# A change to a kernel

A Trainium2 kernel in raw Bass. Each change is traced through the code before it is run; then its result is given, and at the end why.

## The inputs

From the reference program:

~~~python
D_MODEL = 1024
BATCH = 1
SEQ = 512
DEPTH = 2
CTX_LEN = 256
GRID_W = 64
EPS = 1e-6
FOURIER_GROUPS = 4
FOURIER_GD = 64
FOURIER_W = FOURIER_GROUPS * FOURIER_GD
ATT_HEADS = 8
ATT_KV_HEADS = 2
ATT_GROUP = ATT_HEADS // ATT_KV_HEADS
HEAD_DIM = 64
ATT_W = ATT_HEADS * HEAD_DIM
ATT_KV_W = ATT_KV_HEADS * HEAD_DIM
HG_HEADS = 4
HG_DK = 64
HG_DV = 64
HG_W = HG_HEADS * HG_DK
MIX_W = FOURIER_W + ATT_W + HG_W
OFF_FOURIER = 0
OFF_Q = OFF_FOURIER + FOURIER_W
OFF_K = OFF_Q + ATT_W
OFF_V = OFF_K + ATT_KV_W
OFF_FF = OFF_V + ATT_KV_W
OFF_FB = OFF_FF + HG_W
OFF_I = OFF_FB + HG_W
OFF_HQ = OFF_I + HG_W
OFF_G = OFF_HQ + HG_W
PROJ_W = OFF_G + HG_W
D_FF = -(-8 * D_MODEL // (3 * 256)) * 256
ROPE_THETA = 10000.0
Q_BLOCK = 128
HG_CHUNK = 64
N_EVEN = (DEPTH + 1) // 2
N_ODD = DEPTH // 2
D_FF_2 = 2816
NORM_EPS = 1e-6
ATTN_HEADS = 8
ATTN_WIDTH = ATTN_HEADS * HEAD_DIM
ROT_DIM = HEAD_DIM // 4
ROPE_THETA_2 = 500000.0
MOBA_BLOCK = 256
MOBA_TOPK = 3
MOBA_Q_CHUNK = 32
def setup_inputs(seed=0):
    out = dict(first_inputs(seed))
    for name, value in second_inputs(seed + 1).items():
        if name != "x":
            out[name + "_2"] = value
    return out
def setup_inputs(seed=0):
    import zlib
    import numpy as np
    out = dict(_drawn_inputs(seed))
    spreads = {}
    factors = {'q_norm': 8.0,
     'k_norm': 8.0,
     'hg_norm': 4.688,
     'lru_gate_a_b_2': 39.458,
     'lru_gate_x_b_2': 8.0}
    for name, (base, spread) in spreads.items():
        noise = np.random.default_rng([zlib.crc32(name.encode()), seed]).standard_normal(out[name].shape)
        drawn = base * np.exp(spread * noise) if base else spread * noise
        out[name] = __import__('jax').numpy.asarray(drawn.astype(out[name].dtype))
    for name, factor in factors.items():
        out[name] = (out[name] * factor).astype(out[name].dtype)
    return out
~~~

## The kernel

This version passes the check below. Parts that the changes do not touch are left out, as marked.

~~~python
from contextlib import ExitStack
import numpy as np
import concourse.bass as bass
from concourse import mybir
F32 = mybir.dt.float32
F32R = mybir.dt.float32r
U8 = mybir.dt.uint8
ALU = mybir.AluOpType
ACT = mybir.ActivationFunctionType
AX_X = mybir.AxisListType.X
P = 128
D = 1024
NC = D // P
SEQ, CTX = 512, 256
TOK = SEQ + CTX
BANK = 512
DEPTH = 2
HD = 64
DFF = 2816
GROUPS = [8, 8, 6]
PANEL = NC * 2 * P
EPS = 1e-6
MOD = 6 * NC
SH_A, SC_A, G_A, SH_F, SC_F, G_F = (NC * j for j in range(6))
UF, UQ, UK, UV, UFF, UFB, UI, UHQ, UG, UN = 0, 2, 6, 7, 8, 10, 12, 14, 16, 18
LEVELS = 7
SCALE = HD ** -0.5
NEG = -1e30
# ... lines 29 to 38 left out
COL, NCOL = column_map()
class Ticket:
    def __init__(self, sem, c, k=0, i=None):
        self.sem, self.c, self.k, self.i = sem, c, k, i
    def value(self):
        return self.i * self.k + self.c if self.k else self.c
    def at(self, step):
        return Ticket(self.sem, self.c + self.k * step)
class Carry:
    def __init__(self, book):
        self.t, self.stamp = [], None
        book.carries.append(self)
        self.book = book
    def set(self, *t):
        self.t, self.stamp = list(t), self.book.loop
    def add(self, *t):
        if self.stamp is not self.book.loop:
            self.t = []
        self.t, self.stamp = self.t + list(t), self.book.loop
# ... lines 58 to 71 stand in the diff
        final = {c: list(c.t) for c in self.carries if c.stamp is loop}
        for c, t, stamp in before:
# ... lines 74 to 86 stand in the diff
            for e in self.engines:
                e.flush()
        self.loop = None
        for c in self.carries:
            if c.stamp is loop:
# ... lines 92 to 98 stand in the diff
        self.book, self.e, self.sem, self.n, self.known, self.near = book, engine, sem, 0, {}, {}
        self.pending = []
        book.engines.append(self)
    def do(self, op, *args, inc=True, sem=None, **kw):
        if not self.book.dry:
            self.flush(op.__name__ in ("activation", "copy_predicated"))
            ins = op(*args, **kw)
            if sem is not None:
                ins.then_inc(sem, 1)
            elif inc:
                ins.then_inc(self.sem, 1)
        if sem is not None or not inc:
            return None
        self.n += 1
# ... lines 113 to 119 stand in the diff
        for t in tickets:
            if t is None:
                continue
            seen = self.near.get(t.sem) if t.k else self.known.get(t.sem)
            if t.k and (seen is None or seen[0] is not self.book.loop or seen[1] < t.c) or \
                    not t.k and (seen is None or seen < t.c):
                self.pending.append(t)
                if t.k:
                    self.near[t.sem] = (self.book.loop, t.c)
                else:
                    self.known[t.sem] = t.c
    def flush(self, fence=False):
        for t in self.pending:
            self.e.wait_ge(t.sem, t.value())
        if fence and any(t.k for t in self.pending):
            self.e.nop(nofuse=True)
        self.pending = []
    def take(self, carry):
        loop = self.book.loop
        if loop is None or carry.stamp is loop:
            self.wait(*carry.t)
        elif self.book.dry:
            loop["guards"].append((self, carry))
        elif carry in loop["final"]:
            self.wait(*[Ticket(t.sem, t.c - loop["per"][t.sem], loop["per"][t.sem], loop["i"])
                        if t.sem in loop["per"] else t for t in loop["final"][carry]])
        else:
# ... lines 147 to 157 stand in the diff
            return scope.enter_context(nc.sbuf_tensor(name, shape, dt))
        def semaphore(name):
            return stack.enter_context(nc.semaphore(name))
        book = Book(nc)
        T = Engine(book, nc.tensor, semaphore("tensor_done"))
        A = Engine(book, nc.scalar, semaphore("scalar_done"))
        V = Engine(book, nc.vector, semaphore("vector_done"))
        G = Engine(book, nc.gpsimd, semaphore("gpsimd_done"))
        SP = nc.sync
# ... lines 167 to 173 stand in the diff
        WL = [sb(f"WL{s}", [P, NC, 2 * P], F32R) for s in range(2)]
        C = sb("C", [P, NCOL])
# ... lines 176 to 186 stand in the diff
        def load(eng, *pairs):
            sem = semaphore(f"load_{loads[0]}")
            loads[0] += 1
            eng.flush()
            for dst, src in pairs:
                eng.e.dma_start(dst, src).then_inc(sem, 16)
            return Ticket(sem, 16 * len(pairs))
        def col(name, j=0, n=1):
            return C[:, ds(COL[name] + j, n)]
        def everyone(*engines):
            return [Ticket(e.sem, e.n) for e in (engines or (T, A, V, G))]
        for s in range(2):
            SP.dma_start(raw[:, s, :], panels[s]).then_inc(raw_in[s], 16)
        with nc.sync.Fori(1, n_panels // 2) as i:
            for s in range(2):
                SP.wait_ge(low_done, i * 2 + (s - 1))
# ... lines 203 to 208 stand in the diff
        def split(offset=0):
            n = split_n[0] + offset
            loop = book.loop
            k, i = (1, loop["i"]) if loop else (0, None)
            s = n % 2
            A.wait(Ticket(raw_in[s], 16 * (n // 2 + 1), 16 * k, i))
            A.take(used[s])
            A.do(ac.activation, WH[s].rearrange("p k n -> p (k n)"), raw[:, s, :], ACT.Copy, sem=high_done)
# ... lines 217 to 223 stand in the diff
            k2, i = (2, loop["i"]) if loop else (0, None)
            if not last:
# ... lines 226 to 231 stand in the diff
                    T.take(bank[2 + j])
                for k in range(nk):
                    T.wait(*ready(k))
                    for q, (w, x) in enumerate(((WH, XH), (WH, XL), (WL, XH))):
# ... lines 236 to 238 left out
                        if ctx:
                            t = T.do(te.matmul, PS[:, 2 + j, 0:CTX], lhsT, x[:, k, SEQ:TOK], start=st, stop=sp,
                                     inc=sp)
                bank[j].set(t)
                if ctx:
                    bank[2 + j].set(t)
# ... lines 245 to 251 stand in the diff
                    panel(u, nk, rhs, ready, ctx, epilogue, first + u, False)
# ... lines 253 to 260 stand in the diff
                panel(0, nk, rhs, ready, ctx, epilogue, first + 2 * pairs + u, final and u == left - 1)
# ... lines 262 to 290 stand in the diff
            return t
        def normed(XH, XL, ctx, gain, shift, free):
# ... lines 293 to 316 left out
        def split_chunks(XH, XL, src, n, ctx, src_ready, free):
            tickets = []
# ... lines 319 to 325 stand in the diff
                t = A.do(ac.activation, XH[:, c, 0:N], src(c)[:, 0:N], ACT.Copy)
                V.wait(t)
# ... lines 328 to 371 stand in the diff
                XL = sb(f"XL_{tag}", [P, NC, N], F32R, scope)
# ... lines 373 to 385 stand in the diff
                            A.wait(t)
# ... lines 387 to 401 left out
                        V.wait(ta)
# ... lines 403 to 405 left out
                        hid.set(tv)
# ... lines 407 to 431 stand in the diff
                for a, b, q in spans(ctx):
                    t = V.do(ve.scalar_tensor_tensor, X[:, ds(c, 1), a:b], PS[:, ds(2 * q + j, 1), 0:b - a],
# ... lines 434 to 439 stand in the diff
            A.wait(*src_t)
            A.take(c_SQ[0])
# ... lines 442 to 486 left out
        def attend(scope, tag, dest, n_chunks, prep, tiles, K, Vt, v_half, groups, t_kv, t_mask,
# ... lines 488 to 490 left out
            PT = [sb(f"PT{s}_{tag}", [P, TOK], F32, scope) for s in range(2)]
            OT = [sb(f"OT{s}_{tag}", [P, P], F32, scope) for s in range(2)]
# ... lines 493 to 499 stand in the diff
            for grp in range(groups):
                kv_of = (lambda c: grp) if groups > 1 else (lambda c: c)
                def body(i, grp=grp):
# ... lines 503 to 537 left out
                    def turn(x, t_exp):
# ... lines 539 to 559 left out
                        V.take(c_PT[b])
# ... lines 561 to 566 stand in the diff
                        b, nkt = x % 2, nk // P
# ... lines 568 to 580 left out
                        t = V.do(ve.tensor_scalar, OT[ob][:, h * HD:(h + 1) * HD], PS[:, 6, v0:v0 + HD], rinv[b][:],
# ... lines 582 to 605 stand in the diff
            A.wait(*t_dst)
            for j in range(n):
# ... lines 608 to 611 left out
                t = A.do(ac.activation, dst(j), PS[:, b, 0:P], ACT.Copy)
# ... lines 613 to 619 stand in the diff
                Z = sb(f"Z_{l}", [P, 2, SEQ], F32, scope)
                FX = sb(f"FX_{l}", [P, 2, SEQ // P, SEQ], F32, scope)
                FC = sb(f"FC_{l}", [P, 2, CTX // P, CTX], F32, scope)
                G.wait(*t_in)
                t_tab = load(G, (WF[:], w_four[l]), (FX[:], dft_x), (FC[:], dft_c))
# ... lines 625 to 631 stand in the diff
                    T.take(bank[b])
# ... lines 633 to 637 left out
                    t_ab = A.do(ac.activation, AB[:, tt].rearrange("p a b n -> p (a b n)"), PS[:, b, :], ACT.Copy)
# ... lines 639 to 645 stand in the diff
                            t = T.do(te.matmul, PS[:, fc, 0:n], AB[:, a // P + x // 2, fc, x % 2, :],
# ... lines 647 to 659 left out
# ... lines 660 to 666 stand in the diff
                kr = sb(f"kr_{l}", [P, TOK], F32, scope)
# ... lines 668 to 672 left out
                T.wait(t_tab)
                V.wait(t_tab)
# ... lines 675 to 683 left out
                N = TOK if ctx else SEQ
# ... lines 685 to 697 left out
# ... lines 698 to 704 stand in the diff
# ... lines 705 to 764 left out
                N = TOK if ctx else SEQ
# ... lines 766 to 916 left out
                def next_state(d, w):
# ... lines 918 to 934 left out
# ... lines 935 to 948 stand in the diff
                    t = head_norm(O[:, fc, 0:N], O[:, fc, 0:N], N, col("hg_norm", l), c_O.t)
# ... lines 950 to 970 stand in the diff
            outs = semaphore("out_landed")
            A.wait(*wait)
            A.flush()
            ac.dma_start(out, X[:, :, 0:SEQ]).then_inc(outs, 16)
            ac.wait_ge(outs, 16)
        with ExitStack() as first:
            cv = sb("cv", [P, NC, 2], F32, first)
            t = load(A, (cv[:], cvec))
            A.wait(t)
            t_cv = A.do(ac.activation, cv[:], cv[:], ACT.Silu)
# ... lines 981 to 995 stand in the diff
                    U = sb(f"U_{l}", [P, UN, TOK], F32, mixing)
                    with ExitStack() as scope:
                        XH = sb(f"XHp_{l}", [P, NC, TOK], F32R, scope)
# ... lines 999 to 1007 stand in the diff
                                ta = A.do(ac.activation, U[:, ds(c, 1), 0:SEQ], PS[:, j:j + 1, 0:SEQ], ACT.Copy)
                                bank[j].set(ta)
                                if ctx:
                                    V.wait(t)
                                    tv = V.do(ve.tensor_copy, U[:, ds(c, 1), SEQ:TOK], PS[:, 2 + j:3 + j, 0:CTX])
# ... lines 1013 to 1019 stand in the diff
                            gemm((UN - UHQ) // 2, NC, (XH, XL), ready, False, project(False), first=UHQ // 2)
# ... lines 1021 to 1023 left out
                    with ExitStack() as scope:
                        N = TOK if full else SEQ
# ... lines 1026 to 1074 stand in the diff
            with ExitStack() as scope:
                Y = sb(f"Y_{tag}", [P, NC, SEQ], F32, scope)
                c_Y = Carry(book)
                c_Y.set(*everyone())
                def down(c, grp, j, t):
# ... lines 1080 to 1083 left out
                        t = V.do(ve.tensor_copy, y, PS[:, j:j + 1, :])
# ... lines 1085 to 1095 stand in the diff
                KR = sb("KR2", [P, SEQ], F32, scope)
# ... lines 1097 to 1101 left out
                V.wait(t_tab)
# ... lines 1103 to 1111 left out
                attend(scope, "m", lambda c, q0: U[:, ds(c, 1), q0:q0 + P], 4, prep, tiles,
                       lambda kv, h, k0, n: KZ[h][:, k0:k0 + n],
# ... lines 1114 to 1120 stand in the diff
                r_, i_, u_, a_ = ([sb(f"lru_{n}{s}", [P, SEQ], F32, scope) for s in range(2)] for n in "riua")
# ... lines 1122 to 1139 left out
                for c in range(4):
# ... lines 1141 to 1175 left out
                    V.wait(t, t2)
# ... lines 1177 to 1180 left out
                    t = V.do(ve.tensor_tensor, U[:, 4 + c, :], r_[s][:], U[:, 16 + c, :], ALU.mult)
# ... lines 1182 to 1188 stand in the diff
                V.wait(*t_in)
# ... lines 1190 to 1202 left out
                    c_y[s].set(t)
# ... lines 1204 to 1212 stand in the diff
                with ExitStack() as scope:
# ... lines 1214 to 1221 stand in the diff
                    t = attention2(U, everyone())
# ... lines 1223 to 1225 left out
                with ExitStack() as scope:
# ... lines 1227 to 1241 stand in the diff
    for h in range(heads):
        base = (source if source is not None else h) * HD
        for first, w in pairs:
# ... lines 1245 to 1293 left out
    causal = np.where(np.arange(P)[None, :] <= np.arange(P)[:, None], 0, NEG).astype(f)
    return dict(mats=mats, rope1=rope1, rope2=rope2, dft_x=dft(SEQ), dft_c=dft(CTX), masks=masks, causal=causal,
                head_mask=np.repeat(np.eye(2, dtype=f), HD, 0))
# ... lines 1297 to 1307 left out
    both = np.concatenate([gate.reshape(D, DFF // P, P), up.reshape(D, DFF // P, P)], 2).reshape(D, 2 * DFF)
    both = column_panels(both)
    out, at = [], 0
    for nk in GROUPS:
# ... lines 1312 to 1335 left out
    panels = np.concatenate(parts, 0)
    assert len(panels) % 2 == 0, len(panels)
    ada = np.concatenate([column_panels(a["w_ada"][l]) for l in range(DEPTH)], 0)
# ... lines 1339 to 1344 left out
    return dict(xT=xT, cvec=cvec, cols=np.ascontiguousarray(cols), panels=panels, ada_panels=ada, w_four=w_four,
                lru_gates=gates, **tables())
# ... lines 1347 to 1358 left out
~~~

## The check

Each version is built for the chip and then run in the instruction-level simulator with its race detector on. The run must end, and the outputs must be finite and agree with the reference within bounds. A version can fail by a data race, a semaphore race, a deadlock, NaN or inf, wrong values, a read of memory that it has not written, or a refusal by the build. The simulator fills memory that was never written with NaN and refuses most reads of bytes that still belong to an earlier tile. The race detector takes semaphore waits and drains, with what follows from them, as order. Queue order serves between TensorE's matmuls and transposes, except in the row-tile case below; on another engine it does not order a compute instruction's write after an earlier compute instruction's read, whatever the distance. It also counts as data races, when nothing orders them, two engines on one PSUM bank and 32-partition quadrant, reads included; two matmuls from different row tiles of one tiling mode into one bank and quadrant; and two Pool instructions in which different Q7 cores both read or both write the same 16 partitions, the cores being counted from each operand's start partition. A wait on an engine's compute instruction covers its earlier compute instructions. Most reads of SBUF or PSUM bytes last written under another tensor's name are refused, padding included.

## Change 1, to the kernel above

~~~diff
--- before.py
+++ after.py
@@ -58,14 +58,18 @@
 class Book:
     def __init__(self, nc):
         self.nc, self.engines, self.carries, self.loop, self.dry = nc, [], [], None, False
-    def repeat(self, steps, body):
+    def repeat(self, steps, body, peel=False):
         if steps == 1:
             body(0)
             return
+        first = 0
+        if peel:
+            body(0)
+            first = 1
         before = [(c, list(c.t), c.stamp) for c in self.carries]
         base = {e: e.n for e in self.engines}
         known = {e: dict(e.known) for e in self.engines}
-        self.loop, self.dry = {"guards": [], "final": {}, "per": {}, "i": None}, True
+        self.loop, self.dry = {"guards": [], "final": {}, "per": {}, "i": None, "first": first}, True
         loop = self.loop
         body(0)
         per = {e.sem: e.n - base[e] for e in self.engines}
@@ -74,13 +78,15 @@
             c.t, c.stamp = t, stamp
         for e in self.engines:
             e.n, e.known = base[e], known[e]
+        for c, t in final.items():
+            final[c] = [Ticket(x.sem, x.c - per[x.sem] * first) if x.sem in per else x for x in t]
         self.loop, self.dry = None, False
         for engine, carry in loop["guards"]:
             if carry in final:
                 engine.wait(*carry.t)
         for e in self.engines:
             e.flush()
-        with self.nc.Fori(0, steps) as i:
+        with self.nc.Fori(first, steps) as i:
             loop.update(per=per, final=final, i=i)
             self.loop = loop
             body(i)
@@ -92,7 +98,7 @@
                 c.t, c.stamp = [t.at(steps - 1) for t in c.t], None
         for e in self.engines:
             assert e.n == base[e] + per[e.sem]
-            e.n = base[e] + steps * per[e.sem]
+            e.n = base[e] + (steps - first) * per[e.sem]
             e.near = {}
 class Engine:
     def __init__(self, book, engine, sem):
@@ -113,7 +119,8 @@
         loop = self.book.loop
         if loop is None:
             return Ticket(self.sem, self.n)
-        return Ticket(self.sem, self.n, loop["per"].get(self.sem, 0), loop["i"])
+        per = loop["per"].get(self.sem, 0)
+        return Ticket(self.sem, self.n - per * loop["first"], per, loop["i"])
     def wait(self, *tickets):
         if self.book.dry:
             return
@@ -147,11 +154,9 @@
             self.wait(*carry.t)
 def ds(start, n):
     return slice(start, start + n) if isinstance(start, int) else bass.ds(start, n)
-MARKS = []
 def program(nc, xT, cvec, cols, panels, ada_panels, w_four, lru_gates, mats, rope1, rope2, dft_x, dft_c, masks,
-            causal, head_mask, out, dbg=None, stop=None):
-    n_panels = panels.shape[0] if stop is None else \
-        dict(mix0=14, ffn0=48, mix1=62, ffn1=96, b00=130, b01=144, b02=178, b10=212, b11=228)[stop]
+            causal, head_mask, out):
+    n_panels = panels.shape[0]
     stack = ExitStack()
     with stack:
         def sb(name, shape, dt=F32, scope=stack):
@@ -167,7 +172,7 @@
         te, ac, ve, gp = nc.tensor, nc.scalar, nc.vector, nc.gpsimd
         raw_in = [semaphore(f"panel_landed_{s}") for s in range(2)]
         high_done, low_done = semaphore("panel_high"), semaphore("panel_low")
-        ada_in = [semaphore(f"ada_landed_{s}") for s in range(2)]
+        ada_in = [semaphore(f"ada_landed_{s}") for s in range(8)]
         X = sb("X", [P, NC, TOK])
         raw = sb("raw", [P, 2, PANEL])
         WH = [sb(f"WH{s}", [P, NC, 2 * P], F32R) for s in range(2)]
@@ -176,11 +181,14 @@
         M = sb("M", [P, mats.shape[1], P])
         mod = sb("mod", [P, DEPTH, MOD, 2])
         SQ = [sb(f"SQ{s}", [P, TOK]) for s in range(2)]
+        SS = sb("SS", [P, TOK])
         RS = sb("RS", [P, TOK])
+        eps = sb("eps", [P, 1])
+        one = sb("one", [P, 1])
         HM = sb("HM", [P, 2])
         PS = stack.enter_context(nc.psum_tensor("PS", [P, 8, BANK], F32))
         bank = [Carry(book) for _ in range(8)]
-        c_SQ, c_RS, c_X, c_XN = [Carry(book), Carry(book)], Carry(book), Carry(book), Carry(book)
+        c_SQ, c_RS, c_SS, c_X = [Carry(book), Carry(book)], Carry(book), Carry(book), Carry(book)
         ONES, EYE, BO, RQ, D0, D1, R0, R1, R2, DC, DS = (M[:, j, :] for j in range(11))
         stack.enter_context(nc.Block())
         loads = [0]
@@ -203,6 +211,8 @@
                 SP.dma_start(raw[:, s, :], panels[bass.ds(i * 2 + s, 1)].rearrange("a p n -> p (a n)"))\
                     .then_inc(raw_in[s], 16)
         t_const = load(G, (C[:], cols), (M[:], mats), (HM[:], head_mask))
+        t_eps = V.do(ve.memset, eps[:], EPS)
+        t_one = V.do(ve.memset, one[:], 1.0)
         t_cv_x = load(A, (X[:, :, :], xT))
         split_n = [0]
         used = [Carry(book), Carry(book)]
@@ -217,7 +227,7 @@
             V.wait(Ticket(high_done, n + 1, 2 * k, i))
             V.do(ve.tensor_tensor, WL[s].rearrange("p k n -> p (k n)"), raw[:, s, :],
                  WH[s].bitcast(F32).rearrange("p k n -> p (k n)"), ALU.subtract, sem=low_done)
-        def panel(n_local, nk, rhs, ready, ctx, epilogue, p, last):
+        def panel(n_local, nk, rhs, ready, ctx, epilogue, p, last, beside=None):
             n = split_n[0] + n_local
             s = n % 2
             loop = book.loop
@@ -226,6 +236,8 @@
                 split(n_local + 1)
             XH, XL = rhs
             for j in range(2):
+                if beside:
+                    beside(j)
                 T.wait(Ticket(low_done, n + 1, k2, i))
                 T.take(bank[j])
                 if ctx:
@@ -245,7 +257,7 @@
                 if j == 1:
                     used[s].set(t)
                 epilogue(p * 2 + j, j, t)
-        def gemm(n, nk, rhs, ready, ctx, epilogue, final=False, first=0):
+        def gemm(n, nk, rhs, ready, ctx, epilogue, final=False, first=0, beside=None):
             pairs = n // 2 - (1 if final else 0)
             if pairs == 1:
                 for u in range(2):
@@ -253,8 +265,11 @@
             elif pairs > 1:
                 def body(i):
                     for u in range(2):
-                        panel(u, nk, rhs, ready, ctx, epilogue, i * 2 + (first + u), False)
-                book.repeat(pairs, body)
+                        panel(u, nk, rhs, ready, ctx, epilogue, i * 2 + (first + u), False,
+                              (lambda j: beside(i, 2 * u + j)) if beside else None)
+                    if beside:
+                        beside(i, 4)
+                book.repeat(pairs, body, pairs > 2)
             split_n[0] += 2 * pairs
             left = n - 2 * pairs
             for u in range(left):
@@ -262,29 +277,41 @@
                 split_n[0] += 1
         def spans(ctx):
             return [(0, SEQ, 0), (SEQ, TOK, 1)] if ctx else [(0, SEQ, 0)]
-        def mean_square(src, n, ctx):
+        def squares_begin(ctx):
+            V.take(c_SS)
+            c_SS.set(V.do(ve.memset, SS[:, 0:TOK if ctx else SEQ], 0.0))
+        def squares(src, u, ctx, *ready):
             N = TOK if ctx else SEQ
+            A.wait(*ready)
+            A.take(c_SQ[u])
+            t = A.do(ac.activation, SQ[u][:, 0:N].unsqueeze(1), src, ACT.Square)
+            V.wait(t)
+            V.take(c_SS)
+            t2 = V.do(ve.tensor_tensor, SS[:, 0:N], SS[:, 0:N], SQ[u][:, 0:N], ALU.add)
+            c_SQ[u].set(t2)
+            c_SS.set(t2)
+            return t
+        def squares_end(ctx):
+            T.take(c_SS)
             T.take(bank[6])
             T.take(bank[7])
+            for a, b, q in spans(ctx):
+                t = T.do(te.matmul, PS[:, 6 + q, 0:b - a], ONES, SS[:, a:b], start=True, stop=True)
+            c_SS.set(t)
+            inverse_root(6, TOK if ctx else SEQ, t)
+        def mean_square(src, n, ctx):
+            squares_begin(ctx)
+            N = TOK if ctx else SEQ
             for c in range(n):
-                u = c % 2
-                A.take(c_SQ[u])
-                A.take(c_X)
-                t = A.do(ac.activation, SQ[u][:, 0:N], src(c)[:, 0:N], ACT.Square)
-                T.wait(t)
-                for a, b, q in spans(ctx):
-                    t = T.do(te.matmul, PS[:, 6 + q, 0:b - a], ONES, SQ[u][:, a:b], start=c == 0, stop=c == n - 1)
-                c_SQ[u].set(t)
-            inverse_root(6, N, t)
+                squares(src(c)[:, 0:N].unsqueeze(1), c % 2, ctx)
+            squares_end(ctx)
         def inverse_root(b, N, t):
-            V.wait(t)
-            V.take(c_RS)
+            A.wait(t, t_eps)
+            A.take(c_RS)
             flat = PS[:, b:b + 2, :].rearrange("p b n -> p (b n)")
-            t = V.do(ve.tensor_scalar, RS[:, 0:N], flat[:, 0:N], EPS, None, ALU.add)
+            t = A.do(ac.activation, RS[:, 0:N], flat[:, 0:N], ACT.Sqrt, bias=eps[:])
             bank[b].set(t)
             bank[b + 1].set(t)
-            A.wait(t)
-            t = A.do(ac.activation, RS[:, 0:N], RS[:, 0:N], ACT.Sqrt)
             V.wait(t)
             t = V.do(ve.reciprocal, RS[:, 0:N], RS[:, 0:N])
             c_RS.set(t)
@@ -319,7 +346,6 @@
             N = TOK if ctx else SEQ
             A.wait(*free)
             V.wait(*free)
-            mark("split_w_out")
             A.wait(*src_ready)
             V.wait(*src_ready)
             for c in range(n):
@@ -328,44 +354,80 @@
                 tickets.append(V.do(ve.tensor_tensor, XL[:, c, 0:N], src(c)[:, 0:N],
                                     XH[:, c, 0:N].bitcast(F32), ALU.subtract))
             return lambda k: [tickets[k]]
-        def modulation(l, cv, t_cv):
-            scope = ExitStack()
-            ada_raw = sb(f"ada_raw_{l}", [P, 2, NC, 2 * P], F32, scope)
-            A.wait(*everyone())
-            def body(i):
-                for s in range(2):
-                    loop = book.loop
-                    k, it = (16, loop["i"]) if loop else (0, None)
-                    A.take(c_ada[s])
-                    if not book.dry:
-                        A.flush()
-                        ac.dma_start(ada_raw[:, s, :, :].rearrange("p k n -> p (k n)"),
-                                     ada_panels[bass.ds(i * 2 + (l * MOD // 2 + s), 1)]
-                                     .rearrange("a p n -> p (a n)")).then_inc(ada_in[s], 16)
-                    T.wait(Ticket(ada_in[s], 16 * (l * MOD // 4 + 1), k, it))
-                    T.wait(t_cv)
-                    T.take(bank[4 + s])
-                    for j in range(2):
-                        for k_ in range(NC):
-                            t = T.do(te.matmul, PS[:, 4 + s, j * 2:j * 2 + 2], ada_raw[:, s, k_, j * P:(j + 1) * P],
-                                     cv[:, k_, :], start=k_ == 0, stop=k_ == NC - 1, inc=k_ == NC - 1 and j == 1)
-                    c_ada[s].set(t)
-                    V.wait(t)
-                    V.wait(t_const)
-                    bias = C[:, ds(i * 4 + (COL["b_ada"] + l * MOD + 2 * s), 2)].unsqueeze(2).broadcast_to([P, 2, 2])
-                    t = V.do(ve.tensor_tensor, mod[:, l, ds(i * 4 + 2 * s, 2), :],
-                             PS[:, 4 + s, 0:4].rearrange("p (a b) -> p a b", a=2), bias, ALU.add)
-                    bank[4 + s].set(t)
-            book.repeat(MOD // 4, body)
-            t = Ticket(V.sem, V.n)
-            V.wait(t)
-            for sc in (SC_A, SC_F):
-                t = V.do(ve.tensor_scalar, mod[:, l, sc:sc + NC, :], mod[:, l, sc:sc + NC, :], 1.0, None, ALU.add)
+        def modulation_buffers(tag, n, scope):
+            ring = sb(f"ada_{tag}", [P, n, NC, 2 * P], F32, scope)
+            AD[:] = [sb(f"AD{s}_{tag}", [P, 2, 2 * P], F32, scope) for s in range(2)]
+            for s in range(2):
+                c_ada[s].set(*everyone())
+                c_AD[s].set(*everyone())
+            return ring
+        def modulation_fetch(ring, slot, n):
+            G.take(c_ada[slot])
+            if not book.dry:
+                G.flush()
+                gp.dma_start(ring[:, slot].rearrange("p k n -> p (k n)"),
+                             ada_panels[ds(n, 1)].rearrange("a p n -> p (a n)")).then_inc(ada_in[slot], 16)
+        def modulation_terms(ring, slot, landed, both=True):
+            s = slot % 2
+            V.wait(landed, t_cv)
+            V.take(c_AD[s])
+            t = None
+            for k in range(NC):
+                V.wait(t)
+                for q in range(2 if both else 1):
+                    if k == 0:
+                        t = V.do(ve.tensor_scalar, AD[s][:, q, :], ring[:, slot, 0, :], cv[:, 0, q:q + 1], None,
+                                 ALU.mult)
+                    else:
+                        t = V.do(ve.scalar_tensor_tensor, AD[s][:, q, :], ring[:, slot, k, :], cv[:, k, q:q + 1],
+                                 AD[s][:, q, :], ALU.mult, ALU.add)
+            c_ada[slot].set(t)
+            c_AD[s].set(t)
+            return t
+        def modulation_sum(slot, l, p, terms, both=True):
+            s = slot % 2
+            b = 4 + s
+            T.wait(terms, t_one)
+            T.take(bank[b])
+            for j in range(2):
+                for q in range(2 if both else 1):
+                    t = T.do(te.matmul, PS[:, b, 2 * j + q:2 * j + q + 1], AD[s][:, q, j * P:(j + 1) * P], one[:],
+                             start=True, stop=True, inc=j == 1 and q == both)
+            c_AD[s].set(t)
+            V.wait(t, t_const)
+            n = 2 if both else 1
+            bias = C[:, ds(p * 2 + (COL["b_ada"] + l * MOD), 2)].unsqueeze(2).broadcast_to([P, 2, n])
+            t = V.do(ve.tensor_tensor, mod[:, l, ds(p * 2, 2), 0:n],
+                     PS[:, b, 0:4].rearrange("p (a b) -> p a b", a=2)[:, :, 0:n], bias, ALU.add)
+            bank[b].set(t)
+        def one_plus(l, sc, n=2):
+            t = V.do(ve.tensor_scalar, mod[:, l, sc:sc + NC, 0:n], mod[:, l, sc:sc + NC, 0:n], 1.0, None, ALU.add)
             A.wait(t)
             V.wait(t)
-            scope.close()
-        c_ada = [Carry(book), Carry(book)]
-        def ffn(tag, ctx, gain, shift, down, final=False):
+        def modulation_beside(ring, l, first, rounds, pairs, both=True):
+            n0 = ada_count[0]
+            ada_count[0] += rounds * pairs
+            plan = {1: ("F0 F1", "V0", "V1 S0", "", "S1"), 2: ("F0 F1", "V0 F2", "V1 S0 F3", "S1 V2 V3", "S2 S3")}
+            terms = {}
+            def beside(i, x):
+                loop = book.loop
+                for what in plan[rounds][x].split():
+                    m = int(what[1])
+                    p = i * (2 * rounds) + (first + m)
+                    if what[0] == "F":
+                        modulation_fetch(ring, m % 2, p + l * (MOD // 2))
+                    elif what[0] == "V":
+                        k, it = (16 * rounds, loop["i"]) if loop else (0, None)
+                        landed = 16 * (n0 + m // 2 + 1 + (0 if loop else i * rounds))
+                        terms[m] = modulation_terms(ring, m % 2, Ticket(ada_in[m % 2], landed, k, it), both)
+                    else:
+                        modulation_sum(m % 2, l, p, terms[m], both)
+            return beside
+        c_ada = [Carry(book) for _ in range(8)]
+        c_AD = [Carry(book) for _ in range(2)]
+        AD = []
+        ada_count = [0]
+        def ffn(tag, ctx, gain, shift, down, begin, final=False, ada=None):
             N = TOK if ctx else SEQ
             with ExitStack() as scope:
                 XH = sb(f"XH_{tag}", [P, NC, N], F32R, scope)
@@ -373,13 +435,11 @@
                 HH = sb(f"HH_{tag}", [P, NC, N], F32R, scope)
                 HL = sb(f"HL_{tag}", [P, NC, N], F32R, scope)
                 GA = [sb(f"GA{s}_{tag}", [P, N], F32, scope) for s in range(1)]
-                mark("ffn " + tag)
-                mean_square(lambda c: X[:, c, :], NC, ctx)
-                mark(" normed")
+                squares_end(ctx)
+                begin()
                 ready = normed(XH, XL, ctx, gain, shift, everyone())
                 c_GA, c_hid = Carry(book), Carry(book)
                 for g, nk in enumerate(GROUPS):
-                    mark(" gu")
                     hid = Carry(book)
                     def gate_up(c, j, t, hid=hid):
                         if j == 0:
@@ -407,25 +467,27 @@
                     def c_of(c):
                         return half[0]
                     half = [0]
-                    panel_epilogue(nk, (XH, XL), ready, ctx, gate_up, half)
+                    panel_epilogue(nk, (XH, XL), ready, ctx, gate_up, half, ada(scope, g) if ada else None)
                     t_hid = hid.t
                     def ready_h(k, nk=nk, t_hid=t_hid):
                         return t_hid if k == nk - 1 else [Ticket(V.sem, t_hid[0].c - per_chunk(ctx))]
-                    mark(" down")
                     gemm(NC // 2, nk, (HH, HL), ready_h, ctx, lambda c, j, t, g=g: down(c, g, j, t),
                          final=final and g == len(GROUPS) - 1)
                 return everyone()
         def per_chunk(ctx):
             return 3 if ctx else 2
-        def panel_epilogue(nk, rhs, ready, ctx, gate_up, half):
+        def panel_epilogue(nk, rhs, ready, ctx, gate_up, half, beside):
             pairs = nk // 2
             def body(i):
                 for u in range(2):
                     half[0] = i * 2 + u
-                    panel(u, NC, rhs, ready, ctx, gate_up, 0, False)
-            book.repeat(pairs, body)
+                    panel(u, NC, rhs, ready, ctx, gate_up, 0, False,
+                          (lambda j: beside(i, 2 * u + j)) if beside else None)
+                if beside:
+                    beside(i, 4)
+            book.repeat(pairs, body, True)
             split_n[0] += nk
-        def add_to_x(l, g_col, ctx):
+        def add_to_x(l, g_col, ctx, sum_group, sum_ctx):
             def down(c, g, j, t):
                 V.wait(t)
                 V.take(c_X)
@@ -434,6 +496,8 @@
                              mod[:, l, ds(c + g_col, 1), q:q + 1].rearrange("p a b -> p (a b)"),
                              X[:, ds(c, 1), a:b], ALU.mult, ALU.add)
                     bank[2 * q + j].set(t)
+                if g == sum_group:
+                    t = squares(X[:, ds(c, 1), 0:TOK if sum_ctx else SEQ], j, sum_ctx, t)
                 c_X.set(t)
             return down
         def head_norm(dst, src, N, gain, src_t):
@@ -493,7 +557,7 @@
             nmax = [sb(f"nmax{s}_{tag}", [P, 1], F32, scope) for s in range(2)]
             rsum = [sb(f"rsum{s}_{tag}", [P, 1], F32, scope) for s in range(2)]
             rinv = [sb(f"rinv{s}_{tag}", [P, 1], F32, scope) for s in range(2)]
-            c_QR, c_U = Carry(book), Carry(book)
+            c_QR = Carry(book)
             c_PB, c_PT, c_OT = ([Carry(book), Carry(book)] for _ in range(3))
             c_nm, c_rs = ([Carry(book), Carry(book)] for _ in range(2))
             steps = [(q0, k0, nk, dm, h) for q0, k0, nk, dm in tiles for h in range(2)]
@@ -561,6 +625,7 @@
                         done.append(V.do(ve.tensor_copy, PT[b][:, half:nk], PS[:, 5, 0:nk - half]))
                         bank[5].set(done[-1])
                         V.wait(t_exp)
+                        V.take(c_rs[b])
                         return done, V.do(ve.reciprocal, rinv[b][:], rsum[b][:])
                     def values(x, turned):
                         q0, k0, nk, dm, h = steps[x]
@@ -582,24 +647,26 @@
                                  None, ALU.mult)
                         c_rs[b].set(t)
                         bank[6].set(t)
-                        if h == 1:
-                            T.wait(t)
-                            T.take(bank[7])
-                            t = T.do(te.transpose, PS[:, 7, 0:P], OT[ob][:, :], EYE)
-                            c_OT[ob].set(t)
-                            A.wait(t)
-                            t = A.do(ac.activation, dest(c, q0), PS[:, 7, 0:P].unsqueeze(1), ACT.Copy)
-                            bank[7].set(t)
-                            c_U.set(t)
+                        return (ob, q0, t) if h == 1 else None
+                    def turn_back(ob, q0, t):
+                        T.wait(t)
+                        T.take(bank[7])
+                        t = T.do(te.transpose, PS[:, 7, 0:P], OT[ob][:, :], EYE)
+                        c_OT[ob].set(t)
+                        A.wait(t)
+                        t = A.do(ac.activation, dest(c, q0), PS[:, 7, 0:P].unsqueeze(1), ACT.Copy)
+                        bank[7].set(t)
                     n = len(steps)
-                    exps, turns = {}, {}
+                    exps, turns, back = {}, {}, None
                     for x in range(-2, n):
                         if x + 2 < n:
                             exps[x + 2] = scores(x + 2)
                         if 0 <= x + 1 < n:
                             turns[x + 1] = turn(x + 1, exps[x + 1])
-                        if x >= 0:
-                            values(x, turns[x])
+                        if back:
+                            turn_back(*back)
+                        back = values(x, turns[x]) if x >= 0 else None
+                    turn_back(*back)
                 book.repeat(n_chunks // groups, body)
         def token_major(dst, src, n, t_src, t_dst):
             T.wait(*t_src)
@@ -613,7 +680,6 @@
                 bank[b].set(t)
             return t
         def fourier(l, U, ctx, t_in):
-            mark("AB")
             with ExitStack() as scope:
                 AB = sb(f"AB_{l}", [P, TOK // P, 2, 2, P], F32, scope)
                 WF = sb(f"WF_{l}", [P, 2, 2 * P], F32, scope)
@@ -625,7 +691,6 @@
                 T.wait(*t_in)
                 A.wait(*t_in)
                 V.wait(*t_in)
-                T.wait(t_tab)
                 t_ab = None
                 for tt in range((TOK if ctx else SEQ) // P):
                     b = 4 + tt % 2
@@ -639,7 +704,7 @@
                     bank[b].set(t_ab)
                 for a, n, tab in ((0, SEQ, FX), (SEQ, CTX, FC))[:2 if ctx else 1]:
                     nt = n // P
-                    T.wait(t_ab)
+                    T.wait(t_ab, t_tab)
                     for fc in range(2):
                         T.take(bank[fc])
                         for x in range(2 * nt):
@@ -660,7 +725,6 @@
                     V.wait(t)
             return everyone()
         def attention1(l, U, ctx, t_in):
-            mark("rope_")
             with ExitStack() as scope:
                 tab = sb(f"rope_{l}", [P, 2, TOK], F32, scope)
                 KK = [[sb(f"KK{kv}{h}_{l}", [P, TOK], F32, scope) for h in range(2)] for kv in range(2)]
@@ -698,7 +762,6 @@
             return everyone()
         def hgrn(l, U, ctx, t_in):
             NT = TOK // P
-            mark("cum")
             with ExitStack() as scope:
                 cum = sb(f"cum_{l}", [P, 2, 2, TOK], F32, scope)
                 E = [sb(f"E{d}_{l}", [P, LEVELS + 2, 2, P], F32, scope) for d in range(2)]
@@ -935,14 +998,12 @@
                     c_el[d].set(t)
                     bank[4 + d].set(t)
                 nx, nctx = SEQ // P, CTX // P
-                mark("hg steps")
                 def ctx_body(i):
                     pair((i + nx, i * -1 + (NT - 1)), ctx)
                 def x_body(i):
                     pair((i, i * -1 + (nx - 1)), True)
                 book.repeat(nctx, ctx_body)
                 book.repeat(nx, x_body)
-                mark("hg read")
                 A.wait(*c_O.t)
                 for fc in range(2):
                     t_g = A.do(ac.activation, U[:, UG + fc, 0:N], U[:, UG + fc, 0:N], ACT.Silu)
@@ -950,21 +1011,6 @@
                     V.wait(t, t_g)
                     V.do(ve.tensor_tensor, U[:, 6 + fc, 0:N], O[:, fc, 0:N], U[:, UG + fc, 0:N], ALU.mult)
             return everyone()
-        def mark(name):
-            if dbg is not None:
-                import re
-                m = re.search(r"(\d+)", str(nc.get_next_instruction_name()))
-                MARKS.append((int(m[1]), name))
-        def checkpoint(name):
-            if dbg is not None and name in dbg:
-                sem = semaphore("dbg_" + name)
-                t = everyone()
-                G.wait(*t)
-                G.flush()
-                gp.dma_start(dbg[name], X[:, :, :]).then_inc(sem, 16)
-                for e in (T, A, V, G):
-                    e.wait(Ticket(sem, 16))
-            return stop == name
         def finish(wait):
             for e in (T, V, G):
                 e.flush()
@@ -981,15 +1027,33 @@
             A.wait(t_cv_x, t_const)
             V.wait(t_cv_x, t_const)
             T.wait(t_const)
-            mean_square(lambda c: X[:, c, :], NC, True)
-            mark("mod0")
-            modulation(0, cv, t_cv)
+            with ExitStack() as scope:
+                ring = modulation_buffers("start", 8, scope)
+                for s in range(8):
+                    modulation_fetch(ring, s, s)
+                mean_square(lambda c: X[:, c, :], NC, True)
+                terms = {}
+                for s in range(9):
+                    if s < 8:
+                        terms[s] = modulation_terms(ring, s, Ticket(ada_in[s], 16))
+                    if s:
+                        modulation_sum(s - 1, 0, s - 1, terms[s - 1])
+                V.wait(Ticket(V.sem, V.n))
+                one_plus(0, SC_A)
+                ada_count[0] = 1
+            def ada_in_ffn(scope, g):
+                if g == 0:
+                    ada_ring.append(modulation_buffers("ffn", 2, scope))
+                    return modulation_beside(ada_ring[0], 1, 0, 1, 4)
+                return modulation_beside(ada_ring[0], 1, 8, 2, 4, False) if g == 1 else None
+            ada_ring = []
             split(0)
             for l in range(DEPTH):
                 full = l < DEPTH - 1
                 if l:
-                    mark("mod1")
-                    modulation(l, cv, t_cv)
+                    V.wait(Ticket(V.sem, V.n))
+                    one_plus(l, SC_A)
+                    one_plus(l, SC_F, 1)
                 def gain_of(j, l=l):
                     return lambda c, q: mod[:, l, j + c, q:q + 1]
                 with ExitStack() as mixing:
@@ -999,9 +1063,8 @@
                         XL = sb(f"XLp_{l}", [P, NC, TOK], F32R, scope)
                         free = everyone()
                         if l:
-                            mean_square(lambda c: X[:, c, :], NC, True)
+                            squares_end(True)
                         ready = normed(XH, XL, True, gain_of(SC_A), gain_of(SH_A), free)
-                        mark("win")
                         def project(ctx):
                             def epilogue(c, j, t):
                                 A.wait(t)
@@ -1013,7 +1076,10 @@
                                     bank[2 + j].set(tv)
                             return epilogue
                         if full:
-                            gemm(UN // 2, NC, (XH, XL), ready, True, project(True))
+                            ring = modulation_buffers("win", 2, scope)
+                            gemm(UN // 2, NC, (XH, XL), ready, True, project(True),
+                                 beside=modulation_beside(ring, 0, 8, 2, 4))
+                            one_plus(0, SC_F)
                         else:
                             gemm(UK // 2, NC, (XH, XL), ready, False, project(False))
                             gemm((UHQ - UK) // 2, NC, (XH, XL), ready, True, project(True), first=UK // 2)
@@ -1026,49 +1092,63 @@
                         XH = sb(f"XHo_{l}", [P, NC, N], F32R, scope)
                         XL = sb(f"XLo_{l}", [P, NC, N], F32R, scope)
                         ready = split_chunks(XH, XL, lambda c: U[:, c, :], NC, full, t, t)
-                        add = add_to_x(l, G_A, full)
+                        add = add_to_x(l, G_A, full, 0, full)
+                        squares_begin(full)
                         gemm(NC // 2, NC, (XH, XL), ready, full, lambda c, j, t: add(c, 0, j, t))
-                if checkpoint(f"mix{l}"):
-                    finish(everyone())
-                    return
-                ffn(f"f{l}", full, gain_of(SC_F), gain_of(SH_F), add_to_x(l, G_F, full))
-                if checkpoint(f"ffn{l}"):
-                    finish(everyone())
-                    return
-            mean_square(lambda c: X[:, c, :], NC, False)
+                ffn(f"f{l}", full, gain_of(SC_F), gain_of(SH_F),
+                    add_to_x(l, G_F, full, len(GROUPS) - 1, full), lambda full=full: squares_begin(full),
+                    ada=ada_in_ffn if l == 0 else None)
+            squares_end(False)
+            squares_begin(False)
             V.take(c_RS)
             V.take(c_X)
             for c in range(NC):
                 t = V.do(ve.scalar_tensor_tensor, X[:, c, 0:SEQ], X[:, c, 0:SEQ], col("final", c), RS[:, 0:SEQ],
                          ALU.mult, ALU.mult)
+                t_sq = squares(X[:, c:c + 1, 0:SEQ], c % 2, False, t)
             c_RS.add(t)
-            c_X.set(t)
-        def post_norm(src, g, half, ready):
-            mark("post")
+            c_X.set(t, t_sq)
+        YS = [sb(f"YS{s}", [P, SEQ]) for s in range(2)]
+        c_YS = [Carry(book), Carry(book)]
+        for y in c_YS:
+            y.set(*everyone())
+        def post_norm(src, g, half, ready, more):
             A.wait(*ready)
             V.wait(*ready)
-            mean_square(src, NC, False)
-            V.take(c_RS)
+            squares_end(False)
+            if more:
+                squares_begin(False)
             t = V.do(ve.tensor_scalar, col("post", g * NC, NC), col("post", g * NC, NC), 0.5 if half else 1.0, None,
                      ALU.mult)
             V.wait(t)
             V.take(c_X)
+            V.take(c_RS)
+            t_sq = None
+            t = scaled(0, src, g)
             for c in range(NC):
-                u = c % 2
-                V.take(c_SQ[u])
-                t = V.do(ve.scalar_tensor_tensor, SQ[u][:, 0:SEQ], src(c)[:, 0:SEQ], col("post", g * NC + c),
-                         RS[:, 0:SEQ], ALU.mult, ALU.mult)
+                t_next = scaled(c + 1, src, g) if c + 1 < NC else None
                 V.wait(t)
-                t = V.do(ve.tensor_tensor, X[:, c, 0:SEQ], X[:, c, 0:SEQ], SQ[u][:, 0:SEQ], ALU.add)
-                c_SQ[u].set(t)
-            c_RS.add(t)
-            c_X.set(t)
+                t = V.do(ve.tensor_tensor, X[:, c, 0:SEQ], X[:, c, 0:SEQ], YS[c % 2][:], ALU.add)
+                c_YS[c % 2].set(t)
+                if more:
+                    t_sq = squares(X[:, c:c + 1, 0:SEQ], c % 2, False, t)
+                t_x, t = t, t_next
+            c_RS.add(t_x)
+            c_X.set(t_x, t_sq)
+            out_ready.append(t_x)
+        def scaled(c, src, g):
+            V.take(c_YS[c % 2])
+            return V.do(ve.scalar_tensor_tensor, YS[c % 2][:], src(c)[:, 0:SEQ], col("post", g * NC + c),
+                        RS[:, 0:SEQ], ALU.mult, ALU.mult)
+        out_ready = []
         def pre_gain(g):
             return lambda c, q: col("pre", g * NC + c)
-        def store(dst, evict=True):
+        def store(dst, summed=False):
             def epilogue(c, j, t):
                 A.wait(t)
                 ta = A.do(ac.activation, dst(c), PS[:, j:j + 1, :], ACT.Copy)
+                if summed:
+                    ta = squares(PS[:, j:j + 1, :], j, False, t)
                 bank[j].set(ta)
             return epilogue
         def ffn2(tag, g, final=False):
@@ -1085,11 +1165,12 @@
                     else:
                         t = V.do(ve.tensor_tensor, y, PS[:, j:j + 1, :], y, ALU.add)
                     bank[j].set(t)
+                    if grp == len(GROUPS) - 1:
+                        squares(y, j, False, t)
                     c_Y.set(t)
-                ffn(tag, False, pre_gain(g), None, down, final)
-                post_norm(lambda c: Y[:, c, :], g, True, c_Y.t)
+                ffn(tag, False, pre_gain(g), None, down, lambda: squares_begin(False), final)
+                post_norm(lambda c: Y[:, c, :], g, True, c_Y.t, not final)
         def attention2(U, t_in):
-            mark("rope2_t")
             with ExitStack() as scope:
                 tab = sb("rope2_t", [P, 2, SEQ], F32, scope)
                 cm = sb("cm", [P, P], F32, scope)
@@ -1114,7 +1195,6 @@
                        lambda c, kt: VT[:, kt, ds(c * P, P)], lambda kv, h: h, 1, [t_v], t_tab, cm[:])
             return everyone()
         def lru(U, t_in):
-            mark("WG")
             with ExitStack() as scope:
                 WG = sb("WG", [P, 2, 4, P], F32, scope)
                 xc = [sb(f"xc{s}", [P, SEQ], F32, scope) for s in range(2)]
@@ -1182,7 +1262,6 @@
                     c_u[s].set(t)
             return everyone()
         def short_conv(U, t_in):
-            mark("y =")
             with ExitStack() as scope:
                 y = [sb(f"y{s}", [P, SEQ], F32, scope) for s in range(2)]
                 c_y = [Carry(book), Carry(book)]
@@ -1204,9 +1283,6 @@
             return everyone()
         for l in range(DEPTH):
             ffn2(f"a{l}", 3 * l)
-            if checkpoint(f"b{l}0"):
-                finish(everyone())
-                return
             n_in = (20, 24)[l]
             with ExitStack() as mixing:
                 U = sb(f"U2_{l}", [P, n_in, SEQ], F32, mixing)
@@ -1214,8 +1290,7 @@
                     XH = sb(f"XHq_{l}", [P, NC, SEQ], F32R, scope)
                     XL = sb(f"XLq_{l}", [P, NC, SEQ], F32R, scope)
                     free = everyone()
-                    mark("win")
-                    mean_square(lambda c: X[:, c, :], NC, False)
+                    squares_end(False)
                     ready = normed(XH, XL, False, pre_gain(3 * l + 1), None, free)
                     gemm(n_in // 2, NC, (XH, XL), ready, False, store(lambda c: U[:, ds(c, 1), :]))
                 if l == 0:
@@ -1227,15 +1302,10 @@
                     XH = sb(f"XHr_{l}", [P, NC, SEQ], F32R, scope)
                     XL = sb(f"XLr_{l}", [P, NC, SEQ], F32R, scope)
                     ready = split_chunks(XH, XL, lambda c: U[:, c, :], NC, False, t, t)
-                    gemm(NC // 2, NC, (XH, XL), ready, False, store(lambda c: U[:, ds(c + 8, 1), :]))
-                    post_norm(lambda c: U[:, 8 + c, :], 3 * l + 1, False, everyone())
-            if checkpoint(f"b{l}1"):
-                finish(everyone())
-                return
+                    squares_begin(False)
+                    gemm(NC // 2, NC, (XH, XL), ready, False, store(lambda c: U[:, ds(c + 8, 1), :], True))
+                    post_norm(lambda c: U[:, 8 + c, :], 3 * l + 1, False, everyone(), True)
             ffn2(f"b{l}", 3 * l + 2, final=l == DEPTH - 1)
-            if checkpoint(f"b{l}2"):
-                finish(everyone())
-                return
         finish(everyone())
 def rotation(pairs, heads=2, source=None):
     m = np.zeros((P, P), np.float32)
~~~

### Trace

1. Hunks in order.
   - `Book.repeat` gains `peel`: trip 0 is emitted straight and `Fori(first, steps)` runs the rest. Tickets are shifted by `per * first`.
   - `ada_in` grows from 2 to 8 semaphores. New SBUF: `SS`, `eps`, `one`, later `YS`.
   - `panel`/`gemm` gain `beside`.
   - Square sums move to `SS` on V, with one ones-matmul into banks 6 and 7.
   - `inverse_root` takes Sqrt on A straight from PSUM with bias `eps`.
   - Modulation becomes V products in `AD`, reduced by a matmul against `one` into banks 4 and 5. It runs at the start, beside the `win` gemm, and beside layer 0's ffn.
   - Attention defers `turn_back` by one step and adds `V.take(c_rs[b])`. `fourier` moves `T.wait(t_tab)`.
   - `post_norm` uses `YS` and sums squares of X. Debug marks and checkpoints go.

2. Peel arithmetic. Let an engine have n = B before the peeled body and per = p.
   - After the peel, base = B+p. In the loop a ticket is `self.n - per * first` + p·i, so at i=1, offset o, it is B+p+o, the true count. At i=2 it is B+2p+o.
   - `final` holds B+p+o−p = B+o. `take` subtracts p again and adds p·i, so at i=1 it waits for B+o, which is the peeled trip's own instruction.
   - On exit, `t.at(steps - 1)` gives B+o+p(steps−1), the last trip. `e.n = base + (steps - first) * per` agrees.

3. Panel semaphores under the peel. `split_n` advances only after `repeat`, so panel u in trip i waits low_done n+1+2i. In the peeled trip k is 0 and the value is n+1. At i=1 it is n+3, as needed for two panels per trip. `raw_in` gives 16(n//2+1)+16i in the same way. `pairs > 2`, and group pairs of 4, 4 and 3, leave at least two trips.

4. Is `ada_in` counted right?
   - Start: eight slots, each waits 16; `ada_count` = 1.
   - `win`: 9 panels give 4 pairs and one left. Rounds are 2, n0=1. The peeled trip waits 32 for m=0 and 48 for m=2. At i=1 it is 16·2+32=64, then 80. At i=3 the last is 144 = 16·9, and the count is 1+8=9.
   - ffn g=0: rounds 1, n0=9, waits 160 to 208; count 13. g=1: 16·14=224 onward.
   - Each fetch does `G.take(c_ada[slot])`, set by V's last read, which itself follows the landed wait. Hence only one DMA per semaphore is in flight, as the Trainium skill's DMA page advises.

5. Panels covered. Start does 0..7 (SH_A, SC_A); `win` does p = 4i+8+m, 8..23. For layer 1, g=0 does 0..7 and g=1 does 8..23, with `both` False. Layer 1 needs no context column after SC_A, and `one_plus(l, SC_F, 1)` reads one column only. No unwritten `mod` column is met in the printed lines.

6. `modulation_terms`: each k does `V.wait(t)`, t being the last V product, so both q chains are ordered. T waits `terms, t_one`; V rewrites AD after `c_AD`. The matmuls each write one column with start=True and nothing accumulates, so clearing the bank's bits does no harm. With `both` False only columns 0 and 2 are written, and `[:, :, 0:n]` reads exactly those. `inc=j == 1 and q == both` fires on the last matmul either way.

7. `one_plus(0, SC_F)` after `win` has no V self-wait. SC_F starts at column 32, panels 16..19, written at i=2. At i=3, T takes banks 4 and 5 for S0 and S1, hence waits those V sums. V then waits T's tickets. V is thereby behind its own writes of 16..19; closed by `T.take(bank[b])`.

8. Square sums. `squares_begin` waits `c_SS`, the last matmul reader, then memsets. Each add waits A's square and the former add. A's rewrite of `SQ[u]` waits `c_SQ[u]`. `squares_end` has T take `c_SS`. In `add_to_x`, A waits V's X write, and `c_X` becomes A's ticket, so the next V write of X follows the read. Begin/end pairs besides `mean_square`'s own: mix→ffn, in the second block mix→`post_norm`, ffn→next norm, final scaling→a0, post_norm→next, all with matching widths (TOK for layer 0, SEQ after).

9. `inverse_root`: A waits the matmul and `t_eps`, takes `c_RS`, and reads only 0:N. V's reciprocal waits A. Banks 6 and 7 are released by A's ticket. Bias is an fp32 `[P,1]`, legal.

10. Does `beside` break `ready_h`? It waits `t_hid[0].c - per_chunk(ctx)`. Modulation V products now sit between chunks, so that number falls on a V instruction no earlier than chunk nk−2's last. It waits more, not less.

11. `post_norm`: `scaled(c+1)` writes the other YS half, whose reader's ticket `c_YS` is taken. `V.wait(t)` precedes the add. `c_RS.add(t_x)` is after the last RS reader. `store(..., True)` squares the bank on A after the copy, and `bank[j]` is set to that later A ticket.

12. Attention: `turn_back` is traced before the next `values`, so `c_OT` is set before its next take; the last is flushed after the loop. Fourier: the AB matmuls precede the moved wait. Their operands are left out; 512 columns as (a b n) fit DC and DS from `M`, and FX waits at `T.wait(t_ab, t_tab)`.

13. Space at `win`, bytes per partition: X 24,576; raw 16,384; WH and WL 32,768; M 5,632; mod 768; SQ 6,144; SS and RS 6,144; small ones about 100; U 55,296; XH and XL 49,152; ring 16,384; AD 4,096. That is about 217,400 plus C, whose width is left out. The Trainium skill's SBUF page gives 229,376 active and about 212,992 after the descriptor scratch. The sum is inside the first and about 4.4 KB over the second. Layer 0's ffn makes about 214,400 plus C likewise. How much scratch this build reserves is not in the printed lines, so this stays an open risk of refusal.

14. Weighing: ordering, counts and values close everywhere traced. The riskiest new access is the ring refill by Pool's DMA under V's reads, closed by `G.take(c_ada[slot])`. The one standing threat is space, certain if the full 16 KiB is reserved. The forecast is a pass, with a build refusal as the main alternative.

Verdict before the run: it passes the check (chance of passing: 60 in 100).

### Result

The version passed the check.

## Why change 1 passed

A near version read memory that it had not written, or went out of bounds:

~~~text
RuntimeError: Attempt to read data for sbuf tensor mod (id: 14) accessed memory that's partially uninitialized
~~~

From that version to this one:

~~~diff
--- before.py
+++ after.py
@@ -401,6 +401,6 @@
                      PS[:, b, 0:4].rearrange("p (a b) -> p a b", a=2)[:, :, 0:n], bias, ALU.add)
             bank[b].set(t)
-        def one_plus(l, sc):
-            t = V.do(ve.tensor_scalar, mod[:, l, sc:sc + NC, :], mod[:, l, sc:sc + NC, :], 1.0, None, ALU.add)
+        def one_plus(l, sc, n=2):
+            t = V.do(ve.tensor_scalar, mod[:, l, sc:sc + NC, 0:n], mod[:, l, sc:sc + NC, 0:n], 1.0, None, ALU.add)
             A.wait(t)
             V.wait(t)
@@ -1054,5 +1054,5 @@
                     V.wait(Ticket(V.sem, V.n))
                     one_plus(l, SC_A)
-                    one_plus(l, SC_F)
+                    one_plus(l, SC_F, 1)
                 def gain_of(j, l=l):
                     return lambda c, q: mod[:, l, j + c, q:q + 1]
~~~

The easiest place to break is the context column of layer 1's `mod`. In layer 0's ffn, group 1 calls `modulation_beside(ada_ring[0], 1, 8, 2, 4, False)`. With `both` False, `modulation_sum` writes only `mod[:, l, ds(p * 2, 2), 0:1]`. Panels 8 to 23 are columns 16 to 47, and SC_F is columns 32 to 39, so index 1 of the last axis is never written there.

The near version's `one_plus(l, SC_F)` read both indices of those columns. The message names `mod` and "partially uninitialized", and the differing lines only narrow that read, so the pair is well pinned. Here `one_plus(l, SC_F, 1)` reads `0:n` with n=1.

The other reads fit. `one_plus(l, SC_A)` reads both indices of columns 8 to 15, which group 0 wrote with `both` True. `one_plus(0, SC_F)` follows the `win` gemm, which also writes both. Layer 1's G_A, SH_F, SC_F and G_F are used with `full` False, so `spans` gives only q=0.

The rule is the check's: memory never written may as a rule not be read. The unpatched loop wrote both indices for every column, which protected the old `one_plus` arithmetic. On a chip the near version's stray index would feed nothing printed; not run.

The trace in hindsight. Step 5 decided it: it has layer 1's group 1 with `both` False and closes on `one_plus(l, SC_F, 1)`. The recount agrees: `ada_in` waits of 32, 48, 64, 144, 160, 208 and 224, and about 217,400 bytes at `win`.

The pass settles step 13's doubt: this build accepted a total that, even before C, exceeds the 212,992 bytes left on the SBUF page after a 16 KiB scratch, so that figure did not bind here. Whether a chip would agree is not run.

Step 10 (the body of `gate_up`) and step 12 (AB operands) rested partly on left-out lines. Step 14 ranked the ring refill as riskiest; the near run points to step 5's read.

To carry over. When a change stops producing part of a tensor because later code does not need it, list every remaining whole-slice read of that tensor, in-place updates such as adding one included, and check that each is narrowed to the part still written.
